# Two transformer blocks with several attention mixers, memory attention, FFN and PEER

A Trainium2 kernel in Tile, and a series of changes to it. Each change is traced through the code, then its result is given.

The kernel runs 512 rows of width 1024 through an attention mixer, memory attention and a feed-forward layer, then through `block2` and a routed `peer` layer. Up to `peer`, TensorE forms the products in PSUM banks handed out by `bank`, with eight banks split as three `mm`, two `lg`, two `pt` and one `pv`; ScalarE and VectorE evacuate them, and with GpSimd they normalise and mask. In `mixer2` the generator `gla` is advanced between the yields of the generator `window`, and both the `ps` of `window` and the output `ps` of `gla` accumulate in the single `pv` bank. Tiles of one tag take turns in a fixed number of slots, a tile receiving its slot at its first write. Tile derives all semaphores from the reads and writes, and `put_off` delays the transposes of a normalised row tile behind later matmuls.

## The inputs

The reference program's inputs, by name, type and shape:

~~~text
x: float32 [1, 512, 1024]
mem: float32 [1, 256, 1024]
w_in: float32 [1, 1024, 3080]
b_fgt: float32 [1, 8]
rel_bias: float32 [1, 8, 257]
g_fox_out: float32 [1, 512]
g_chk_out: float32 [1, 512]
w_out: float32 [1, 1024, 1024]
g_mix_pre: float32 [1, 1024]
g_mix_post: float32 [1, 1024]
g_mem_kv: float32 [1, 1024]
w_mq: float32 [1, 1024, 1024]
w_mk: float32 [1, 1024, 1024]
w_mv: float32 [1, 1024, 1024]
w_mo: float32 [1, 1024, 1024]
g_mem_pre: float32 [1, 1024]
g_mem_post: float32 [1, 1024]
w_ff1: float32 [1, 1024, 4096]
w_ff2: float32 [1, 4096, 1024]
g_ff_pre: float32 [1, 1024]
g_ff_post: float32 [1, 1024]
c_2: float32 [1, 1024]
w_ada_2: float32 [1, 1024, 6144]
b_ada_2: float32 [1, 6144]
norm1_w_2: float32 [1, 1024]
w_in_2: float32 [1, 1024, 2320]
attn_sinks_2: float32 [1, 8]
gla_gate_up_2: float32 [1, 16, 256]
gla_gate_bias_2: float32 [1, 256]
gla_norm_w_2: float32 [1, 128]
w_out_2: float32 [1, 1024, 1024]
norm2_w_2: float32 [1, 1024]
peer_wq_2: float32 [1, 1024, 2048]
peer_subkeys_2: float32 [1, 8, 2, 128, 128]
peer_u_2: float32 [1, 16384, 1024]
peer_v_2: float32 [1, 16384, 1024]
final_norm_w_2: float32 [1024]
~~~

## The kernel

This version passes the check below. Parts that the changes do not touch are left out, as marked.

~~~python
from contextlib import ExitStack
import numpy as np
import concourse.bass as bass
import concourse.tile as tile
from concourse import mybir
from concourse.masks import make_identity
F32 = mybir.dt.float32
F32R = mybir.dt.float32r
BF = mybir.dt.bfloat16
I32 = mybir.dt.int32
U32 = mybir.dt.uint32
AF = mybir.ActivationFunctionType
OP = mybir.AluOpType
AX = mybir.AxisListType
PSUM = bass.MemoryType.PSUM
S = 512
D = 1024
NT = S // 128
BIG = 1e30
EPS = 1e-6
class Cols:
    def __init__(self, pool, nt, tag="hT"):
        self.hi = pool.tile([128, nt, 8, 128], F32R, name=tag + "hi")
        self.lo = pool.tile([128, nt, 8, 128], F32R, name=tag + "lo")
    def tile(self, t, k):
        return tuple(x[:, t, k, :] for x in (self.hi, self.lo))
    def span(self, t0, t1, k):
        return tuple(x[:, t0:t1, k, :] for x in (self.hi, self.lo))
class Net:
    def __init__(self, tc, a, out):
        self.tc, self.nc, self.a, self.out = tc, tc.nc, a, out
    BANKS = {"mm": 3, "lg": 2, "pt": 2, "pv": 1}
    def bank(self, tag="mm"):
        return self.psum.tile([128, 512], F32, name=tag, bufs=self.BANKS[tag])
    def pools(self, c, wide, raw, hl, side=None):
        P = lambda name, bufs: c.enter_context(self.tc.tile_pool(reuse_waits="tile", name=name, bufs=bufs, side=side))
        return wide, P("wraw", raw), P("whl", hl)
    def weights(self, src, sub=None):
# ... lines 39 to 41 left out
        raw = raw_p.tile([128, wide], F32, name="wraw")[:, :r * c]
        self.load = nc.sync.dma_start(raw, src.rearrange("p a b -> p (a b)"))
        hi = hl_p.tile([128, wide], F32R, name="whi")[:, :r * c]
        lo = hl_p.tile([128, wide], F32R, name="wlo")[:, :r * c]
# ... lines 46 to 50 left out
    def mm3(self, ps, w, x, start, stop):
        mm = self.nc.tensor.matmul
        mm(ps, w[0], x[0], start=start, stop=False)
        mm(ps, w[0], x[1], start=False, stop=False)
        mm(ps, w[1], x[0], start=False, stop=stop)
    def rsq(self, ms):
        nc = self.nc
        v = self.small.tile([128, 1], F32, name="rv")
        nc.gpsimd.tensor_scalar(v, ms[:, 0:1], EPS, ms[:, 1:2], op0=OP.add, op1=OP.add)
        y = self.small.tile([128, 1], F32, name="ry")
        nc.gpsimd.tensor_tensor(y, v, self.mhalf, op=OP.pow)
        return y
    def bcast_row(self, pool, src, n, name, eng=None, **kw):
        t = pool.tile([128, n], F32, name=name, **kw)
        (eng or self.nc.gpsimd).dma_start(t, bass.AP(tensor=src.tensor, offset=src.offset, ap=[[0, 128], [1, n]]))
        return t
    def square(self, x, ms):
        junk = self.small.tile([128, 512], BF, name="junk", bufs=2)
        self.nc.scalar.activation(junk, x, AF.Square, scale=D ** -0.5, accum_out=ms)
    def norm(self, xt, g, shift=None, out=None, then=None):
        nc = self.nc
        ms = self.small.tile([128, 2], F32, name="ms")
# ... lines 73 to 75 left out
        h = self.row.tile([128, D], F32, name="rowt") if out is None else out
        for sl in ([slice(0, 512), slice(512, D)] if then else [slice(0, D)]):
            nc.vector.scalar_tensor_tensor(h[:, sl], xt[:, sl], r[:, 0:1], g[:, sl], op0=OP.mult, op1=OP.mult)
            if then:
                then(sl)
        if shift is not None:
            for eng, sl in ((nc.gpsimd, slice(0, 512)), (nc.vector, slice(512, D))):
                eng.tensor_add(h[:, sl], h[:, sl], shift[:, sl])
        return h
    def to_T(self, h, hT, t):
        nc = self.nc
        for half in range(2):
            pt = self.bank("pt").rearrange("p (a b) -> p a b", a=4)
            for i in range(4):
                d = half * 4 + i
                nc.tensor.transpose(pt[:, i, :], h[:, d * 128:(d + 1) * 128], self.ident)
            k = slice(half * 4, half * 4 + 4)
            nc.scalar.activation(hT.hi[:, t, k, :], pt, AF.Copy)
            nc.vector.tensor_sub(hT.lo[:, t, k, :], pt, hT.hi[:, t, k, :].bitcast(F32))
    def row_hl(self, hT, i, u):
        u = u.rearrange("p (t n) -> p t n", n=128)
        self.nc.scalar.activation(hT.hi[:, :, i, :], u, AF.Copy)
        self.nc.vector.tensor_sub(hT.lo[:, :, i, :], u, hT.hi[:, :, i, :].bitcast(F32))
    def proj_T(self, ws, x, nt, evacs, tags=("mm", "mm")):
        parts = len(ws)
        banks = [[self.bank(tags[n % len(tags)]) for _ in range(2)] for n in range(parts)]
# ... lines 102 to 112 left out
    def flush(self, keep=0):
        while len(self.put_off) > keep:
            self.put_off.pop(0)()
    def proj_rows(self, ws, x, nt, evac):
        for t in range(nt):
            ps = self.bank()
            for kc, w in enumerate(ws):
                n = w[0].shape[2]
                for kk in range(4):
                    k = kc * 4 + kk
                    self.mm3(ps[:, :n], x.tile(t, k), (w[0][:, kk, :], w[1][:, kk, :]), k == 0, k == 7)
            self.flush(1)
            evac(t, ps[:, :n])
    def post(self, ms, halves, xt):
        nc = self.nc
        r = self.rsq(ms)
        for i in range(2):
            sl = slice(i * 512, (i + 1) * 512)
            nc.vector.scalar_tensor_tensor(xt[:, sl], halves[i], r[:, 0:1], xt[:, sl], op0=OP.mult, op1=OP.add)
    def out_proj(self, src, hT, g, then):
        nc = self.nc
        w0 = [self.weights(src[0, 0]), self.weights(src[0, 1])]
        y0 = self.acc.tile([128, NT, 512], F32, name="y0")
        ms = self.small.tile([128, NT, 2], F32, name="msy", bufs=1)
        def first(t, ps):
            self.square(ps, ms[:, t, 0:1])
            nc.vector.tensor_mul(y0[:, t, :], ps, g[:, 0:512])
        self.proj_rows(w0, hT, NT, first)
        w1 = [self.weights(src[1, 0]), self.weights(src[1, 1])]
        def second(t, ps):
            self.square(ps, ms[:, t, 1:2])
            y = self.row.tile([128, D], F32, name="rowt")[:, 0:512]
            nc.vector.tensor_mul(y, ps, g[:, 512:])
            self.post(ms[:, t, :], (y0[:, t, :], y), self.x[:, t, :])
            then(t)
        self.proj_rows(w1, hT, NT, second)
    def softmax(self, p, w, negmax):
        nc = self.nc
        s = self.small.tile([128, 1], F32, name="sum")
        nc.scalar.activation(p, p, AF.Exp, bias=negmax, scale=-1.0, accum_out=s)
        r = self.small.tile([128, 1], F32, name="rsum")
        nc.vector.reciprocal(r, s)
        nc.vector.tensor_scalar(p, p, r[:, 0:1], None, op0=OP.mult)
    def p_T(self, ps, nb, pp):
        nc = self.nc
        pT = pp.tile([128, 8, 128], F32, name="pT", bufs=2)
        blocks = [p[:, n * 128:(n + 1) * 128] for p in ps for n in range(nb)]
        per = 4 if nb in (1, 2, 4) else 3
        for b0 in range(0, 2 * nb, per):
            group = blocks[b0:b0 + per]
            pt = self.bank("pt").rearrange("p (a b) -> p a b", a=4)
            for n, x in enumerate(group):
                nc.tensor.transpose(pt[:, n, :], x, self.ident)
            nc.scalar.activation(pT[:, b0:b0 + len(group), :], pt[:, 0:len(group), :], AF.Copy)
        return pT[:, 0:2 * nb, :].rearrange("p (j n) t -> p j n t", j=2)
    def attention_pair(self, q, k, v, i, addends, ps, pp):
        nc = self.nc
        rows = [slice(64 * j, 64 * j + 64) for j in range(2)]
        for t in range(NT):
            w = (t + 1) * 128
            lgs = [self.bank("lg") for _ in range(2)]
            for j in range(2):
                nc.tensor.matmul(lgs[j][:, :w], q[rows[j], t * 128:w], k[rows[j], 0:w], start=True, stop=True)
            pair = []
            for j in range(2):
                p = pp.tile([128, S], F32, name="p")
                nm = self.small.tile([128, 1], F32, name="nm")
                nc.vector.tensor_tensor_reduce(p[:, :w], lgs[j][:, :w], addends[j](t, w), 1.0, 3e38, OP.add, OP.min, nm)
                self.softmax(p[:, :w], w, nm[:, 0:1])
                pair.append(p)
            pT = self.p_T(pair, t + 1, pp)
            for st in range(t + 1):
                for j in range(2):
                    h = 2 * i + j
                    nc.tensor.matmul(ps[rows[j], t * 128:w], v[:, st, h * 64:(h + 1) * 64], pT[:, j, st, :],
                                     start=st == 0, stop=st == t)
    def add_square(self, y, sqs, n, pool):
        sq = pool.tile([128, S], F32, name="ysq", bufs=3)
        self.nc.scalar.activation(sq, y, AF.Square)
        if n in (0, 3):
            sqs.append(sq)
        else:
            self.nc.gpsimd.tensor_add(sqs[0], sqs[0], sq)
    def norm_yT(self, ys, sqs, g):
        nc = self.nc
        ms = self.bank("lg")
        for n, sq in enumerate(sqs):
            nc.tensor.matmul(ms, self.ones, sq, start=n == 0, stop=n == 1)
        r = self.neg_rsq(ms, 1.0 / 512)
        for n, y in enumerate(ys):
            nc.vector.scalar_tensor_tensor(y, y, g[:, n:n + 1], r, op0=OP.mult, op1=OP.mult)
    def mixer(self, hT):
        nc, a = self.nc, self.a
        with ExitStack() as c:
            big = c.enter_context(self.tc.tile_pool(reuse_waits="tile", name="mixbig", bufs=1))
            qkp = c.enter_context(self.tc.tile_pool(reuse_waits="tile", name="mixqk", bufs=4))
            pp = c.enter_context(self.tc.tile_pool(reuse_waits="tile", name="mixp", bufs=6))
            qk = {}
            v = {}
            def evac(name, ch):
                def f(m, ps):
                    n = name if name[1] == "q" else "k"
                    t = qk[name, ch * 2 + m] = qkp.tile([128, S], F32, name=n, bufs=5 if n == "k" else 4)
                    nc.scalar.activation(t, ps, AF.Copy, scale=-0.125 if name[1] == "q" else 1.0)
                return f
            def q_k(name, ch):
                w = self.weights(a["w_in_qk"][["fq", "fk", "cq", "ck"].index(name) * 2 + ch])
                self.proj_T([w], hT, NT, [evac(name, ch)])
            def val(name, i):
                v[name] = big.tile([128, NT, 512], F32, name=name)
                ws = [self.weights(a["w_in_v"][i, 0]), self.weights(a["w_in_v"][i, 1])]
                self.proj_rows(ws, hT, NT, lambda t, ps: nc.scalar.activation(v[name][:, t, :], ps, AF.Copy))
# ... lines 225 to 228 left out
            ct = big.tile([128, NT, 8], F32, name="ct")
            cs = big.tile([8, S], F32, name="cs")
# ... lines 231 to 234 left out
            gy = big.tile([128, 32], F32, name="gy")[:, 0:8]
# ... lines 236 to 238 left out
            def fox(i):
                def addend(h):
                    cb = self.bcast_row(pp, cs_d[h:h + 1, :], S, "hb", bufs=4)
                    def f(t, w):
                        b = pp.tile([128, S], F32, name="cbias", bufs=4)
                        nc.vector.tensor_scalar(b[:, :w], cb[:, :w], ct[:, t, h:h + 1], None, op0=OP.add)
                        nc.gpsimd.affine_select(out=b[:, w - 128:w], in_=b[:, w - 128:w], pattern=[[-1, 128]],
                                                compare_op=OP.is_ge, fill=BIG, base=0, channel_multiplier=1)
                        return b[:, :w]
                    return f
# ... lines 249 to 253 left out
            def chk(i):
                def addend(h):
                    b = pp.tile([128, S], F32, name="hb", bufs=4)
                    nc.gpsimd.dma_start(b, a["rel"][h])
                    nc.vector.tensor_scalar(b, b, -1.0, None, op0=OP.mult)
                    nc.gpsimd.memset(b[0:64, 448:512], BIG)
                    return lambda t, w: b[:, S - w:]
# ... lines 261 to 284 left out
    def forget(self, hT, cs, ct):
        nc, a = self.nc, self.a
        pool = self.row
        tile8 = lambda n, dt=F32: pool.tile([128, 8, 128], dt, name="rowt")
        wfr = self.small.tile([128, 8, 8], F32, name="wfr", bufs=1)
# ... lines 290 to 299 left out
        bf = self.small.tile([8, 1], F32, name="bf", bufs=1)
        nc.gpsimd.dma_start(bf, a["b_fgt"].rearrange("o h -> h o"))
        zz = pool.tile([8, 2, S], F32, name="rowt")
# ... lines 303 to 305 left out
        one = self.small.tile([8, 1], F32, name="one8", bufs=1)
# ... lines 307 to 312 left out
    def logsig(self, e, z):
        nc = self.nc
        nc.scalar.activation(e, z, AF.Abs)
        nc.scalar.activation(e, e, AF.Exp, scale=-1.0)
        nc.vector.tensor_scalar(e, e, 1.0, None, op0=OP.add)
        nc.scalar.activation(e, e, AF.Ln)
        nc.vector.scalar_tensor_tensor(z, z, 0.0, e, op0=OP.min, op1=OP.subtract)
    def mem_kv(self, mk_d, mv_d, between):
        nc, a = self.nc, self.a
        g = self.bcast_row(self.gain, a["g_mem_kv"], D, "gain", nc.sync)
        with ExitStack() as c:
            mp = c.enter_context(self.tc.tile_pool(reuse_waits="tile", name="memT", bufs=1))
            mT = Cols(mp, 2, tag="mT")
            for t in range(2):
                m = self.row.tile([128, D], F32, name="rowt")
                nc.sync.dma_start(m, a["mem"][0, t * 128:(t + 1) * 128, :])
                self.to_T(self.norm(m, g, None, m), mT, t)
            mk = mp.tile([128, 8, 256], F32, name="mk")
            mv = mp.tile([128, 2, D], F32, name="mv")
            def evac(ch):
                return lambda m, ps: nc.scalar.activation(mk[:, ch * 2 + m, :], ps, AF.Copy)
# ... lines 334 to 342 left out
    def mem_attention(self, hT, mk, mv):
        nc, a = self.nc, self.a
        with ExitStack() as c:
            big = c.enter_context(self.tc.tile_pool(reuse_waits="tile", name="memq", bufs=1))
            pp = c.enter_context(self.tc.tile_pool(reuse_waits="tile", name="memp", bufs=6))
            ptp = c.enter_context(self.tc.tile_pool(reuse_waits="tile", name="mempt", bufs=2))
            mq = big.tile([128, 8, S], F32, name="mq")
            def evac(ch):
                return lambda m, ps: nc.scalar.activation(mq[:, ch * 2 + m, :], ps, AF.Copy, scale=-1.0 / 16)
# ... lines 352 to 355 left out
            for h in range(4):
                pT = ptp.tile([128, 2, S], F32, name="mpT")
                for t in range(NT):
# ... lines 359 to 362 left out
                    nm = self.small.tile([128, 1], F32, name="nm")
                    nc.vector.tensor_reduce(nm, lg[:, 0:256], axis=AX.X, op=OP.min)
                    p = pp.tile([128, 256], F32, name="mp")
                    s = self.small.tile([128, 1], F32, name="sum")
                    nc.scalar.activation(p, lg[:, 0:256], AF.Exp, bias=nm[:, 0:1], scale=-1.0, accum_out=s)
                    r = self.small.tile([128, 1], F32, name="rsum")
# ... lines 369 to 381 left out
    def feed_forward(self, hT, g, side, then):
        nc, a = self.nc, self.a
        with ExitStack() as c:
            rp = c.enter_context(self.tc.tile_pool(reuse_waits="tile", name="ffr", bufs=2))
            tp = c.enter_context(self.tc.tile_pool(reuse_waits="tile", name="fft", bufs=3))
            ap = c.enter_context(self.tc.tile_pool(reuse_waits="tile", name="ffacc", bufs=1))
            y = ap.tile([128, NT, D], F32, name="ffy")
            ms = self.small.tile([128, NT, 2], F32, name="msy", bufs=1)
            for gr in range(8):
                r = (rp.tile([128, 4, S], F32R, name="rhi"), rp.tile([128, 4, S], F32R, name="rlo"))
                def evac(ch):
                    def f(m, ps):
                        u = tp.tile([128, S], F32, name="ffu")
                        nc.scalar.activation(u, ps, AF.Relu)
                        nc.scalar.activation(u, u, AF.Square)
                        nc.scalar.activation(r[0][:, ch * 2 + m, :], u, AF.Copy)
                        nc.vector.tensor_sub(r[1][:, ch * 2 + m, :], u, r[0][:, ch * 2 + m, :].bitcast(F32))
                    return f
# ... lines 400 to 402 left out
                else:
                    for ch in range(2):
                        self.proj_T(ws[ch:ch + 1], hT, NT, [evac(ch)])
                ws = [self.weights(a["w_ff2"][gr, half]) for half in range(2)]
                tiles = [(t, half) for half in range(2) for t in range(NT)]
                if gr == 7:
                    tiles.sort()
                for t, half in tiles:
                    w = ws[half]
                    ps = self.bank()
                    sl = slice(t * 128, (t + 1) * 128)
                    for k in range(4):
                        self.mm3(ps, (r[0][:, k, sl], r[1][:, k, sl]), (w[0][:, k, :], w[1][:, k, :]),
                                 k == 0, k == 3)
                    o = y[:, t, half * 512:(half + 1) * 512]
                    if gr == 0:
                        nc.vector.tensor_copy(o, ps)
                    else:
                        nc.vector.tensor_add(o, ps, o)
                    if gr == 7:
                        self.square(o, ms[:, t, half:half + 1])
                        (nc.vector if half else nc.gpsimd).tensor_mul(o, o, g[:, half * 512:(half + 1) * 512])
                        if half:
                            self.flush(1)
                            self.post(ms[:, t, :], (y[:, t, 0:512], o), self.x[:, t, :])
                            then(t)
                if gr == 1:
# ... lines 430 to 432 left out
    def modulation(self, mod, pool):
        nc, a = self.nc, self.a
        cs = pool.tile([128, 16], F32, name="cs")[:, 0:8]
        nc.gpsimd.dma_start(cs, a["c_2"].rearrange("o (k p) -> p (o k)", p=128))
        e = pool.tile([128, 16], F32, name="silu")[:, 0:8]
# ... lines 438 to 441 left out
        for n in range(6):
            acc = pool.tile([128, D], F32, name="macc")
            for q in range(4):
                w = pool.tile([128, 2048], F32, name="wada")
# ... lines 446 to 455 left out
            hi = self.row.tile([128, D], F32R, name="rowt")
            nc.scalar.activation(hi, acc, AF.Copy)
            lo = self.row.tile([128, D], F32R, name="rowt")
            nc.gpsimd.tensor_sub(lo, acc, hi.bitcast(F32))
            b = self.row.tile([1, D], F32, name="rowt")
# ... lines 461 to 469 left out
    def mod_row(self, mod, n, pool=None):
        return self.bcast_row(pool or self.gain, mod[n:n + 1, :], D, "gain")
    def gla(self, qT, kT, b, v, gnw, outs, big, pp):
        nc = self.nc
        for i in range(2):
            att = pp.tile([128, 2, NT, 128], F32, name="att", bufs=1)
            bi = b[:, i, :]
            for lev in range(-1, 7):
                if lev < 0:
                    ql, kl = qT[i], kT[i]
                else:
                    m = 1 << lev
                    e = pp.tile([128, S], F32, name="ge")
                    bv = bi.rearrange("p (n w) -> p n w", w=2 * m)
                    ev = e.rearrange("p (n w) -> p n w", w=2 * m)
                    nc.gpsimd.tensor_sub(ev, bv, bv[:, :, m - 1:m].to_broadcast([128, S // (2 * m), 2 * m]))
                    nc.scalar.activation(e, e, AF.Abs)
                    nc.scalar.activation(e, e, AF.Exp, scale=-1.0)
                    ql = pp.tile([128, S], F32, name="gql")
                    nc.vector.tensor_mul(ql, qT[i], e)
                    kl = pp.tile([128, S], F32, name="gkl")
                    nc.gpsimd.tensor_mul(kl, kT[i], e)
                pss = [self.bank("mm").rearrange("p (a b) -> p a b", a=NT) for _ in range(2)]
                for t in range(NT):
                    c = slice(t * 128, (t + 1) * 128)
                    for j in range(2):
                        r = slice(64 * j, 64 * j + 64)
                        nc.tensor.matmul(pss[j][:, t, :], kl[r, c], ql[r, c], start=True, stop=True)
                for j, ps in enumerate(pss):
                    if lev < 0:
                        nc.vector.tensor_mul(att[:, j], ps, self.ident[:, None, :].to_broadcast([128, NT, 128]))
                    else:
                        nc.vector.copy_predicated(
                            att[:, j], self.levmask[:, lev:lev + 1, :].to_broadcast([128, NT, 128]), ps)
                yield
            qb = pp.tile([128, S], F32, name="gql")
            nc.scalar.activation(qb, bi, AF.Exp)
            last = bi.rearrange("p (t w) -> p t w", w=128)[:, :, 127:128]
            dec = self.small.tile([128, NT], F32, name="dec", bufs=2)
            nc.scalar.activation(dec[:, :, None], last, AF.Exp)
            nc.vector.tensor_mul(qb, qb, qT[i])
            kd = pp.tile([128, S], F32, name="gkl")
            nc.vector.tensor_sub(kd.rearrange("p (t w) -> p t w", w=128), last.to_broadcast([128, NT, 128]),
                                 bi.rearrange("p (t w) -> p t w", w=128))
            nc.scalar.activation(kd, kd, AF.Exp)
            nc.gpsimd.tensor_mul(kd, kd, kT[i])
            states = pp.tile([128, NT, 128], F32, name="gst", bufs=1)
            kdT = pp.tile([128, NT - 1, 128], F32, name="ge")
            pt = self.bank("pt").rearrange("p (a b) -> p a b", a=4)
            for t in range(NT - 1):
                nc.tensor.transpose(pt[:, t, :], kd[:, t * 128:(t + 1) * 128], self.ident)
            nc.scalar.activation(kdT, pt[:, 0:NT - 1, :], AF.Copy)
            for t in range(NT - 1):
                ps = self.bank("pt")
# ... lines 524 to 533 left out
            for j in range(2):
# ... lines 535 to 537 left out
                for t in range(NT):
                    c = slice(t * 128, (t + 1) * 128)
                    if t:
                        nc.tensor.matmul(ps[:, c], states[r, t, :], qb[r, c], start=True, stop=False)
                    nc.tensor.matmul(ps[:, c], v[:, t, 128 + h * 128:128 + (h + 1) * 128], att[:, j, t, :],
                                     start=t == 0, stop=True)
                o = big.tile([128, S], F32, name=f"g{'qk'[j]}{i}")
                nc.scalar.activation(o, ps, AF.Copy)
                sq = pp.tile([128, S], F32, name="gkl")
                nc.scalar.activation(sq, o, AF.Square)
                ms = self.bank("lg")
                nc.tensor.matmul(ms, self.ones, sq, start=True, stop=True)
                nc.vector.scalar_tensor_tensor(o, o, gnw[:, 0:1], self.neg_rsq(ms, 1.0 / 128), op0=OP.mult, op1=OP.mult)
                outs.append(o)
                yield
    def silu_times(self, o, g, pp):
        nc = self.nc
        e = pp.tile([128, S], F32, name="ge")
        nc.scalar.activation(e, g, AF.Exp)
        nc.gpsimd.tensor_mul(o, o, g)
        nc.scalar.activation(e, e, AF.Ln, bias=self.one[:, 0:1])
        nc.scalar.activation(e, e, AF.Exp, scale=-1.0)
        nc.vector.tensor_mul(o, o, e)
    def neg_rsq(self, ms, scale):
        nc = self.nc
        vy = self.row.tile([128, 2, S], F32, name="rowt")
# ... lines 564 to 567 left out
        nc.vector.scalar_tensor_tensor(v, ms, EPS / scale, v, op0=OP.add, op1=OP.mult)
        nc.vector.scalar_tensor_tensor(y, v, -1.5, y, op0=OP.add, op1=OP.mult)
        return y
    def window(self, heads, qT, kT, v, sink, nsink, pp):
        nc = self.nc
        rows = [slice(64 * j, 64 * j + 64) for j in range(2)]
        for i in heads:
            ps = self.bank("pv")
            for t in range(NT):
                nb = min(t + 1, 2)
                w = nb * 128
                c = slice(t * 128, (t + 1) * 128)
                lgs = [self.bank("lg") for _ in range(2)]
                for j in range(2):
                    nc.tensor.matmul(lgs[j][:, :w], qT[i][rows[j], c], kT[rows[j], (t + 1) * 128 - w:(t + 1) * 128],
                                     start=True, stop=True)
                pt = self.bank("pt").rearrange("p (a b) -> p a b", a=4)
                for j in range(2):
                    h = i + 4 * j
                    p = pp.tile([128, 256], F32, name="wp", bufs=3)
                    mx = self.small.tile([128, 1], F32, name="mx")
                    nc.vector.tensor_tensor_reduce(p[:, :w], lgs[j][:, :w], self.wmask[:, 256 - w:], 1.0, 3e38,
                                                   OP.add, OP.min, mx)
                    nm = self.small.tile([128, 1], F32, name="nm")
                    nc.vector.tensor_scalar(nm, mx, nsink[:, h:h + 1], None, op0=OP.min)
                    s = self.small.tile([128, 1], F32, name="sum")
                    nc.scalar.activation(p[:, :w], p[:, :w], AF.Exp, bias=nm[:, 0:1], scale=-1.0, accum_out=s)
                    es = self.small.tile([128, 1], F32, name="es")
                    nc.scalar.activation(es, sink[:, h:h + 1], AF.Exp, bias=nm[:, 0:1])
                    nc.vector.tensor_add(s, s, es)
                    nc.vector.reciprocal(s, s)
                    nc.vector.tensor_scalar(p[:, :w], p[:, :w], s[:, 0:1], None, op0=OP.mult)
                    for n in range(nb):
                        nc.tensor.transpose(pt[:, j * nb + n, :], p[:, n * 128:(n + 1) * 128], self.ident)
                pT = pp.tile([128, 4, 128], F32, name="wpT")
                nc.scalar.activation(pT[:, 0:2 * nb, :], pt[:, 0:2 * nb, :], AF.Copy)
                for n in range(nb):
                    for j in range(2):
                        nc.tensor.matmul(ps[rows[j], c], v[:, t + 1 - nb + n, j * 64:j * 64 + 64], pT[:, j * nb + n, :],
                                         start=n == 0, stop=n == nb - 1)
                if t == NT - 1:
                    nc.scalar.activation(qT[i], ps, AF.Copy)
                yield
    def mixer2(self, hT):
        nc, a = self.nc, self.a
        with ExitStack() as c:
            big = c.enter_context(self.tc.tile_pool(reuse_waits="tile", name="m2big", bufs=1))
            pp = c.enter_context(self.tc.tile_pool(reuse_waits="tile", name="m2p", bufs=2))
            self.levmask = big.tile([128, 7, 128], U32, name="levmask")
            nc.gpsimd.dma_start(self.levmask, self.levmask_d)
            self.window_mask(big)
            kT = big.tile([128, S], F32, name="akT")
            lru = self.row.tile([16, S + 256], F32, name="rowt")
            lr, up = lru[:, 0:S], lru[:, S:]
            nc.gpsimd.dma_start(up, a["gla_gate_up_2"][0])
            gb = big.tile([128, 2], F32, name="gb")
            nc.gpsimd.dma_start(gb, a["gla_gate_bias_2"].rearrange("o (i p) -> p (o i)", p=128))
            sink = big.tile([128, 24], F32, name="sink")[:, 0:8]
# ... lines 626 to 628 left out
            def keep(names, scale=1.0):
                def evac(m, ps):
                    t = tiles[names[m]] = big.tile([128, S], F32, name=names[m])
                    nc.scalar.activation(t, ps, AF.Copy, scale=scale)
                return evac
            def proj(ch, *args):
                self.proj_T([self.weights(a["w_in_qk_2"][ch])], hT, NT, [keep(*args)])
            def k_lr(m, ps):
                if m == 0:
                    nc.scalar.activation(kT, ps, AF.Copy)
                else:
                    nc.scalar.activation(lr, ps[0:16, :], AF.Copy)
# ... lines 641 to 643 left out
            z = big.tile([128, 2, S], F32, name="b")
            scr = self.row.tile([128, 2, S], F32, name="rowt")
# ... lines 646 to 651 left out
            reset = self.row.tile([128, NT, 128], F32, name="rowt")
# ... lines 653 to 657 left out
            v = big.tile([128, NT, 640], F32, name="v2")
# ... lines 659 to 662 left out
            T = lambda p, n: [tiles[f"{p}{i}"] for i in range(n)]
            nsink = big.tile([128, 24], F32, name="nsink")[:, 0:8]
            nc.vector.tensor_scalar(nsink, sink, -1.0, None, op0=OP.mult)
            gnw = big.tile([128, 1], F32, name="gnw")
# ... lines 667 to 670 left out
            for h in range(2):
                if h:
                    proj(4, ("aq2", "aq3"), -0.125)
                for _ in self.window((2 * h, 2 * h + 1), T("aq", 2 * h + 2), kT, v, sink, nsink, pp):
                    next(gla)
                for _ in range(2):
                    next(gla)
# ... lines 678 to 688 left out
    def level_masks(self, out):
        nc = self.nc
        it = self.row.tile([128, 8, 128], I32, name="rowt")
# ... lines 692 to 695 left out
        ft = self.row.tile([128, 8, 128], F32, name="rowt")
# ... lines 697 to 700 left out
        ge = self.row.tile([128, 8, 128], F32, name="rowt")
        for lev in range(8):
            nc.vector.tensor_scalar(ge[:, lev, :], x, float(1 << lev), None, op0=OP.is_ge)
        mask = self.row.tile([128, 8, 128], U32, name="rowt")
        nc.vector.tensor_sub(mask[:, 0:7, :], ge[:, 0:7, :], ge[:, 1:8, :])
        nc.gpsimd.dma_start(out, mask[:, 0:7, :])
    def window_mask(self, pool):
        nc = self.nc
        self.wmask = pool.tile([128, 256], F32, name="wmask")
        nc.gpsimd.memset(self.wmask, 0.0)
        nc.gpsimd.affine_select(out=self.wmask[:, 0:128], in_=self.wmask[:, 0:128], pattern=[[1, 128]],
                                compare_op=OP.is_gt, fill=BIG, base=0, channel_multiplier=-1)
        nc.gpsimd.affine_select(out=self.wmask[:, 128:256], in_=self.wmask[:, 128:256], pattern=[[-1, 128]],
                                compare_op=OP.is_ge, fill=BIG, base=0, channel_multiplier=1)
    def top16(self, x, v, ix, pp, n):
        nc = self.nc
        nc.vector.max(v[:, 0:8], x)
        nc.vector.max_index(ix[:, 0:8], v[:, 0:8], x)
        y = pp.tile([128, n], F32, name=f"rest{n}")
        nc.vector.match_replace(y, v[:, 0:8], x, -3e38)
        nc.vector.max(v[:, 8:16], y)
        nc.vector.max_index(ix[:, 8:16], v[:, 8:16], y)
    def route(self, hT, psum, pk, sel, gates, fill):
        nc, a = self.nc, self.a
        sc0 = pk.tile([128, 16, 128], F32, name="sc0")
        with ExitStack() as c:
            big = c.enter_context(self.tc.tile_pool(reuse_waits="tile", name="rbig", bufs=1))
            pp = c.enter_context(self.tc.tile_pool(reuse_waits="tile", name="rp", bufs=2))
            n = NT - 1
            best = big.tile([128, n, 8, 16], F32, name="best")
            for h in range(8):
                v = pp.tile([128, n, 2, 16], F32, name="tv")
                ix = pp.tile([128, n, 2, 16], U32, name="ix")
                ws = [self.weights(a["peer_wq_2"][2 * h + two], nc.gpsimd) for two in range(2)]
                qs = [psum.tile([128, NT, 128], F32, name="q") for _ in range(2)]
# ... lines 736 to 740 left out
                for two in range(2):
                    m = 2 * h + two
                    skT = pp.tile([128, 128], F32, name="skT", bufs=4)
                    nc.gpsimd.dma_start(skT, a["peer_skT"][m])
                    qT = pp.tile([128, NT, 128], F32, name="qT")
                    nc.scalar.activation(qT, qs[two], AF.Copy)
                    ps = psum.tile([128, NT, 128], F32, name="sc")
                    for t in range(NT):
                        nc.tensor.matmul(ps[:, t, :], qT[:, t, :], skT, start=True, stop=True)
                    sc = pp.tile([128, n, 128], F32, name="sc")
# ... lines 751 to 758 left out
    def top_pairs(self, v, ix, n, best, sel, pp):
        nc = self.nc
        cand = pp.tile([128, n, 112], F32, name="cand")
# ... lines 762 to 765 left out
        pos = pp.tile([128, n, 16], U32, name="pos")
        for t in range(n):
            self.top16(cand[:, t, :], best[:, t, :], pos[:, t, :], pp, 112)
        u = pp.tile([128, 4, n, 16], U32, name="posu")
# ... lines 770 to 773 left out
        f = pp.tile([128, 5, n, 16], F32, name="posf")
        nc.vector.tensor_copy(f[:, 0:4], u)
        nc.vector.tensor_copy(f[:, 4], pos)
        ab = pp.tile([128, 2, n, 16], F32, name="posab")
# ... lines 778 to 780 left out
        ixf = pp.tile([128, n, 2, 16], BF, name="ixf")
        nc.vector.tensor_copy(ixf, ix)
        oh = pp.tile([128, 2, n * 16, 16], BF, name="oh")
# ... lines 784 to 790 left out
    def soften(self, best, gates, n):
# ... lines 792 to 796 left out
        s = self.small.tile([128, n * 8], F32, name=f"gsum{n}", bufs=1)
# ... lines 798 to 800 left out
    def spread(self, sel, gates, psum, g, fill):
        nc = self.nc
        with ExitStack() as c:
            pp = c.enter_context(self.tc.tile_pool(reuse_waits="tile", name="sp", bufs=2))
            for t in range(1, NT):
                pt = psum.tile([128, 4, 128], F32, name="q")
# ... lines 807 to 809 left out
                st = pp.tile([128, 3, 128], F32, name="selT")
                nc.vector.tensor_copy(st, pt[:, 0:3, :])
                for b in range(8):
                    out = pp.tile([128, 128, 16], F32, name="gst")
                    for q in range(4):
                        c0 = b * 16 + q * 4
                        io = self.iotaf[:, None, :].to_broadcast([128, 4, 128])
                        oi = pp.tile([128, 4, 128], F32, name="oi", bufs=4)
# ... lines 818 to 820 left out
                        oj = pp.tile([128, 4, 128], F32, name="oj", bufs=4)
                        nc.vector.tensor_tensor(oj, st[:, 1, c0:c0 + 4, None].to_broadcast([128, 4, 128]), io,
                                                op=OP.is_equal)
                        ps = psum.tile([128, 4, 128], F32, name="g")
# ... lines 825 to 829 left out
    def sparse(self, h2, sc0, sel, gates, pp, rp, y):
        nc, a = self.nc, self.a
        best = rp.tile([128, 1, 8, 16], F32, name="best0", bufs=1)
        ei = []
        def tops():
            for h in range(8):
                v = rp.tile([128, 1, 2, 16], F32, name="tv")
                ix = rp.tile([128, 1, 2, 16], U32, name="ix")
# ... lines 838 to 842 left out
                e = rp.tile([128, 2, 16], F32, name="ef")
# ... lines 844 to 846 left out
                ei.append(rp.tile([128, 2, 16], I32, name="ei", bufs=8))
# ... lines 848 to 850 left out
        hid = rp.tile([128, 128], F32, name="hid", bufs=1)
        def rows_of(n, k):
            r = pp.tile([128, D], F32, name="rows")
            nc.gpsimd.indirect_dma_start(out=r, out_offset=None, in_=a["peer_v_2" if n else "peer_u_2"],
                                         in_offset=bass.IndirectOffsetOnAxis(ap=ei[k // 16][:, n, k % 16:k % 16 + 1],
                                                                             axis=0))
            return r
# ... lines 858 to 876 left out
    def peer(self, hT, h2d, x4d, mod):
        nc, a, tc = self.nc, self.a, self.tc
        DT = S - 128
        KEPT, EARLY = 8, 40
# ... lines 881 to 883 left out
        with ExitStack() as c:
            P = lambda name, bufs, **kw: c.enter_context(tc.tile_pool(reuse_waits="tile", name=name, bufs=bufs, **kw))
# ... lines 886 to 890 left out
            sel = keep.tile([128, NT, 2, 128], F32, name="sel")
            gates = keep.tile([128, NT, 128], F32, name="gates")
            y = keep.tile([128, D], F32, name="ysparse")
            h2t = keep.tile([128, D], F32, name="h2t")
# ... lines 895 to 899 left out
            def hid(limit=128):
# ... lines 901 to 906 left out
                ps = hid_ps.tile([128, DT], F32, name="hidT")
# ... lines 908 to 911 left out
                t = (kept_p if j < KEPT else away_p if aside else hs_p).tile([128, DT], F32, name="aside" if aside else "hs")
# ... lines 913 to 917 left out
            def early(n):
                for _ in range(n):
                    hid(EARLY)
            with ExitStack() as c2:
                psum = c2.enter_context(tc.tile_pool(reuse_waits="tile", name="rpsum", bufs=2, space=PSUM))
# ... lines 923 to 928 left out
            outs = [[outs_p.tile([128, 512], F32, name=f"o{t}{half}") for half in range(2)] for t in range(NT - 1)]
            c3 = c.enter_context(ExitStack())
            rows_p = c3.enter_context(tc.tile_pool(reuse_waits="tile", name="prows", bufs=5))
            r0 = c3.enter_context(tc.tile_pool(reuse_waits="tile", name="r0", bufs=2))
# ... lines 933 to 935 left out
            def load_g(n, parts):
                if n not in gjs:
                    gjs[n] = ga_p.tile([128, DT // 16, 8, 16], F32, name="gj", bufs=2)
                for q in parts:
                    b = slice(q * part, (q + 1) * part)
                    nc.sync.dma_start(gjs[n][:, b], g[b, :, n * 8:n * 8 + 8, :].rearrange("b i j t -> i b j t"))
            def back(p):
                if p < 128 and KEPT <= order[p] < EARLY:
                    i = order[p]
                    hs[i] = back_p.tile([128, DT], F32, name="back")
                    nc.sync.dma_start(hs[i], away[i - KEPT])
            def out(p):
# ... lines 948 to 957 left out
                ah = ga_p.tile([128, DT], F32R, name="ah")
                nc.scalar.activation(ah, x, AF.Copy)
                al = ga_p.tile([128, DT], F32R, name="al")
# ... lines 961 to 973 left out
            def step():
                nonlocal n_u, done
                n_u += 1
                with tc.issue_after(self.lo.ins):
                    while done < n_u * 7 // 5:
                        next(work, None)
                        done += 1
# ... lines 981 to 995 left out
            for t in range(NT):
                xt = fin.tile([128, D], F32, name="fx")
                nc.gpsimd.dma_start(xt, x4d[t])
                o = fin.tile([128, D], F32, name="fo", bufs=2)
# ... lines 1000 to 1004 left out
    def block2(self, mod, hT):
        nc, a, tc = self.nc, self.a, self.tc
        with ExitStack() as c:
            oT = self.mixer2(hT)
            accp = c.enter_context(tc.tile_pool(reuse_waits="tile", name="acc2", bufs=1))
            g1 = self.mod_row(mod, 2, accp)
            s2 = accp.tile([128, D], F32, name="scale2")
# ... lines 1012 to 1017 left out
            pad = self.ctx.enter_context(tc.tile_pool(reuse_waits="tile", name="pad", bufs=1, side="right"))
            pad.tile([128, 24], F32, name="pad")
# ... lines 1020 to 1023 left out
            def half(n):
                sl = slice(n * 512, (n + 1) * 512)
                def f(t, ps):
                    y = self.row.tile([128, D], F32, name="rowt")[:, 0:512]
                    nc.vector.tensor_mul(y, ps, g1[:, sl])
                    (nc.vector if n else nc.gpsimd).tensor_add(self.x[:, t, sl], self.x[:, t, sl], y)
                    if n:
                        fin(t)
                return f
            def fin(t):
                h = self.norm(self.x[:, t, :], s2, sh)
                self.put_off.append(lambda: self.to_T(h, hT, t))
                if t == 0:
                    nc.gpsimd.dma_start(h2d, h)
                nc.gpsimd.dma_start(x4d[t], self.x[:, t, :])
# ... lines 1039 to 1043 left out
    def build(self, ctx):
        tc, nc, a = self.tc, self.nc, self.a
        self.ctx, self.put_off = ctx, []
        P = lambda name, bufs, **kw: ctx.enter_context(tc.tile_pool(reuse_waits="tile", name=name, bufs=bufs, **kw))
        self.const = P("const", 1)
        self.small = P("small", 4)
        self.hT = Cols(P("hT", 1), NT)
        with ExitStack() as c:
            args = self.before_peer(c)
        self.peer(*args)
    def before_peer(self, ctx):
        tc, nc, a = self.tc, self.nc, self.a
        P = lambda name, bufs, **kw: ctx.enter_context(tc.tile_pool(reuse_waits="tile", name=name, bufs=bufs, **kw))
# ... lines 1057 to 1061 left out
        self.ident = const.tile([128, 128], F32, name="ident")
        make_identity(nc, self.ident)
        ones = self.row.tile([128, 128], F32, name="rowt")
        nc.gpsimd.memset(ones, 1.0)
        self.ones_r = const.tile([128, 128], F32R, name="ones")
# ... lines 1067 to 1069 left out
        self.one = const.tile([128, 1], F32, name="one")
        nc.vector.memset(self.one, 1.0)
        self.eps = const.tile([128, 1], F32, name="eps")
        nc.vector.memset(self.eps, EPS)
        self.mhalf = const.tile([128, 1], F32, name="mhalf")
        nc.vector.memset(self.mhalf, -0.5)
        const.tile([128, 8], F32, name="pad")
        ii = self.row.tile([128, 128], I32, name="rowt")
        nc.gpsimd.iota(ii, pattern=[[1, 128]], base=0, channel_multiplier=0)
        self.iotaf = const.tile([128, 128], F32, name="iotaf")
        const.tile([128, 24], F32, name="pad2")
        nc.vector.tensor_copy(self.iotaf, ii)
        def gain(name):
            return self.bcast_row(self.gain, a[name], D, "gain")
        def normed(gname, hT):
            g = gain(gname)
            def then(t):
                h = self.norm(self.x[:, t, :], g)
                self.put_off.append(lambda: self.to_T(h, hT, t))
            return then
# ... lines 1090 to 1092 left out
        with tc.tile_pool(reuse_waits="tile", name="xin", bufs=4) as xin:
            def first():
                g = gain("g_mix_pre")
                for t in range(NT):
                    xt = xin.tile([128, D], F32, name="xin")
                    nc.sync.dma_start(xt, a["x"][0, t * 128:(t + 1) * 128, :])
                    self.to_T(self.norm(xt, g, None, xt), hT, t)
            self.mem_kv(mk_d, mv_d, first)
        yT = self.mixer(hT)
        self.x = P("x", 1).tile([128, NT, D], F32, name="x")
        nc.gpsimd.dma_start(self.x, a["x"][0].rearrange("(t p) d -> p t d", p=128))
        with ExitStack() as c1:
            keep = c1.enter_context(tc.tile_pool(reuse_waits="tile", name="b1keep", bufs=1))
            self.acc = c1.enter_context(tc.tile_pool(reuse_waits="tile", name="acc", bufs=1))
            mk = keep.tile([128, 8, 256], F32, name="mk")
            nc.gpsimd.dma_start(mk, mk_d)
            mv = keep.tile([128, 2, D], F32, name="mv")
# ... lines 1110 to 1116 left out
        with ExitStack() as c1:
            mp = c1.enter_context(tc.tile_pool(reuse_waits="tile", name="mod1", bufs=1))
            mod = tc.dram_tile([6, D], F32, name="mod")
            self.levmask_d = tc.dram_tile([128, 7, 128], U32, name="levmask_d")
            s1 = mp.tile([128, D], F32, name="scale1")
            sh = []
            def then(t):
                if t == 0:
                    n1 = self.row.tile([128, D], F32, name="rowt")
                    w = a["norm1_w_2"]
                    nc.gpsimd.dma_start(n1, bass.AP(tensor=w.tensor, offset=w.offset, ap=[[0, 128], [1, D]]))
                    nc.vector.scalar_tensor_tensor(s1, self.mod_row(mod, 1), 1.0, n1, op0=OP.add, op1=OP.mult)
                    sh.append(self.mod_row(mod, 0))
                h = self.norm(self.x[:, t, :], s1, sh[0])
                self.put_off.append(lambda: self.to_T(h, hT2, t))
            self.feed_forward(hT, gain("g_ff_post"), self.modulation(mod, mp), then)
        return (*self.block2(mod, hT2), mod)
def stat(w):
    n = w.shape[1]
    return np.ascontiguousarray(w.reshape(8, 128, n // 256, 256).transpose(2, 1, 0, 3))
def rows(w):
    n = w.shape[1]
    return np.ascontiguousarray(w.reshape(2, 4, 128, n // 512, 512).transpose(3, 0, 2, 1, 4))
# ... lines 1140 to 1183 left out
def kernel(**inputs):
# ... lines 1185 to 1188 left out
    a = {n: nc.dram_tensor(n, v.shape, mybir.dt.from_np(v.dtype), kind="ExternalInput").ap()
         for n, v in arrays.items()}
    out = nc.dram_tensor("out", (1, S, D), F32, kind="ExternalOutput").ap()
# ... lines 1192 to 1197 left out
~~~

## The check

Each version is built for the chip and then run in the instruction-level simulator with its race detector on. The run must end, and the outputs must be finite and agree with the reference within bounds. A version can fail by a data race (a PSUM bank conflict among them), a semaphore race, a deadlock, NaN or inf, wrong values, a read of memory that it has not written, or a refusal by the build. The simulator fills memory that was never written with NaN and refuses most reads of bytes that still belong to an earlier tile. Tile gives a tile its slot at its first write; tiles of one tag take their slots in the order in which the code first writes them, while other ready work may be reordered; a deadlock over slots is found when the kernel is built.

## Change 1, to the kernel above

~~~diff
--- before.py
+++ after.py
@@ -56,7 +56,7 @@
     def rsq(self, ms):
         nc = self.nc
         v = self.small.tile([128, 1], F32, name="rv")
-        nc.gpsimd.tensor_scalar(v, ms[:, 0:1], EPS, ms[:, 1:2], op0=OP.add, op1=OP.add)
+        self.first.tensor_scalar(v, ms[:, 0:1], EPS, ms[:, 1:2], op0=OP.add, op1=OP.add)
         y = self.small.tile([128, 1], F32, name="ry")
         nc.gpsimd.tensor_tensor(y, v, self.mhalf, op=OP.pow)
         return y
@@ -79,7 +79,7 @@
             if then:
                 then(sl)
         if shift is not None:
-            for eng, sl in ((nc.gpsimd, slice(0, 512)), (nc.vector, slice(512, D))):
+            for eng, sl in ((self.first, slice(0, 512)), (nc.vector, slice(512, D))):
                 eng.tensor_add(h[:, sl], h[:, sl], shift[:, sl])
         return h
     def to_T(self, h, hT, t):
@@ -407,6 +407,7 @@
                 tiles = [(t, half) for half in range(2) for t in range(NT)]
                 if gr == 7:
                     tiles.sort()
+                    self.first = nc.vector
                 for t, half in tiles:
                     w = ws[half]
                     ps = self.bank()
@@ -421,7 +422,7 @@
                         nc.vector.tensor_add(o, ps, o)
                     if gr == 7:
                         self.square(o, ms[:, t, half:half + 1])
-                        (nc.vector if half else nc.gpsimd).tensor_mul(o, o, g[:, half * 512:(half + 1) * 512])
+                        nc.vector.tensor_mul(o, o, g[:, half * 512:(half + 1) * 512])
                         if half:
                             self.flush(1)
                             self.post(ms[:, t, :], (y[:, t, 0:512], o), self.x[:, t, :])
@@ -1026,7 +1027,7 @@
                 def f(t, ps):
                     y = self.row.tile([128, D], F32, name="rowt")[:, 0:512]
                     nc.vector.tensor_mul(y, ps, g1[:, sl])
-                    (nc.vector if n else nc.gpsimd).tensor_add(self.x[:, t, sl], self.x[:, t, sl], y)
+                    nc.vector.tensor_add(self.x[:, t, sl], self.x[:, t, sl], y)
                     if n:
                         fin(t)
                 return f
@@ -1044,6 +1045,7 @@
     def build(self, ctx):
         tc, nc, a = self.tc, self.nc, self.a
         self.ctx, self.put_off = ctx, []
+        self.first = nc.gpsimd
         P = lambda name, bufs, **kw: ctx.enter_context(tc.tile_pool(reuse_waits="tile", name=name, bufs=bufs, **kw))
         self.const = P("const", 1)
         self.small = P("small", 4)
~~~

The change moves the first step of `rsq`, half of `norm`'s shift add and two elementwise steps in `feed_forward` and `block2` from `nc.gpsimd` to `nc.vector`, partly through a new attribute `self.first`. Two things are to be checked: whether `self.first` is bound before every call of `rsq` and `norm`, and whether the `rowt` and `small` slots can still be released in the order their tiles are first written.

`build` executes `self.first = nc.gpsimd` before it calls `before_peer` and `peer`, from which the calls of `norm` and `post` are reached. `feed_forward` rebinds it to `nc.vector` at `gr == 7`, ahead of that group's `post` and `then(t)`. The operands `ms`, `v`, `h`, `shift`, `o`, `g`, `y` and `self.x` are SBUF tiles, which both engines reach. `rsq` mixes the immediate `EPS` with the pointer `ms[:, 1:2]`; the Trainium skill's page on Vector scalar operands gives both forms. The name is bound and usable at each call.

In `rsq`, `v` is last read by the `pow` line and `y` by the scaling that follows, so one tile per tag is live against four `small` slots. In `block2`, `y` is last read by `tensor_add`, before `fin` reaches `h`. An `h` waits in `put_off`, but `self.flush(1)` before each evacuation leaves at most one older `h`. Two `rowt` slots suffice for these tiles, and `modulation` already needs three, for `hi`, `lo` and `b`. Every release precedes, in code order, the first write that needs it.

Verdict: it passes the check.

Result: the version passed the check.

## Change 2, on top of change 1

~~~diff
--- before.py
+++ after.py
@@ -673,9 +673,9 @@
                 if h:
                     proj(4, ("aq2", "aq3"), -0.125)
                 for _ in self.window((2 * h, 2 * h + 1), T("aq", 2 * h + 2), kT, v, sink, nsink, pp):
-                    next(gla)
-                for _ in range(2):
-                    next(gla)
+                    next(gla, None)
+            for _ in gla:
+                pass
             for h in range(2):
                 names = (f"gg{2 * h}", f"gg{2 * h + 1}")
                 proj(5 + h, names, -1.0)
~~~

The change drops the two extra `gla` steps after each `window` pass, lets `next(gla, None)` run out, and drains the rest of `gla` after both passes. Two things are to be checked: whether every entry of `outs` is complete before the gate loop uses it, and whether `window` can release its `pv` bank without waiting, through the `lg` slots, on a `gla` output step placed between its yields.

For each `i`, `gla` yields after eight levels and after two outputs: 20 steps and four `outs.append(o)`. Each `window` call yields 2 × 4 = 8 times, so the passes draw steps 1–8 and 9–16, and `for _ in gla` draws 17–20. That loop stands before the gate loop, so all four entries are complete there.

Steps 9 and 10 are outputs of `i` = 0, and they fall after `t` = 0 and `t` = 1 of head 2. That head's `ps` was first written at `t` = 0 and is read out only under `if t == NT - 1`. `pv` has one slot, so the output `ps` of step 9 waits for `window`.

Behind that `ps` come `o`, `sq` and then `ms = self.bank("lg")`. The `lgs` of `window` at `t` = 1 follow `ms` in code, and one tag is first written in code order, so they wait for `ms`. The circle closes: the held `pv` needs `t` = 1 to 3, these need `lgs`, `lgs` need `ms`, `ms` needs `gla`'s `ps`, and that needs the held `pv`.

Verdict: it deadlocks.

Result: the version deadlocked.

~~~text
DeadlockException: Deadlock detected!
Tile gain_8931 (needed by I-8932, InstDMACopy from kernel.py::65) is waiting for a slot of tag 'gain' (without tag= or offset=, a tile's tag is its name) of pool 'gain' (bufs=2); all of that tag's slots are held by gain_8926, gain_8928.
Tile att_8337 (needed by I-8348, InstTensorTensor from kernel.py::501) is waiting for a slot of tag 'att' (without tag= or offset=, a tile's tag is its name) of pool 'm2p' (bufs=1); all of that tag's slots are held by att_7666.
Tile whi_8955 (needed by I-8957, InstActivation from kernel.py::48) is waiting for a slot of tag 'whi' (without tag= or offset=, a tile's tag is its name) of pool 'whl' (bufs=3); all of that tag's slots are held by whi_8756, whi_8830, whi_8947.
[cut]
~~~

## Change 3, to the kernel above

~~~diff
--- before.py
+++ after.py
@@ -474,47 +474,54 @@
         for i in range(2):
             att = pp.tile([128, 2, NT, 128], F32, name="att", bufs=1)
             bi = b[:, i, :]
-            for lev in range(-1, 7):
-                if lev < 0:
-                    ql, kl = qT[i], kT[i]
-                else:
-                    m = 1 << lev
-                    e = pp.tile([128, S], F32, name="ge")
-                    bv = bi.rearrange("p (n w) -> p n w", w=2 * m)
-                    ev = e.rearrange("p (n w) -> p n w", w=2 * m)
-                    nc.gpsimd.tensor_sub(ev, bv, bv[:, :, m - 1:m].to_broadcast([128, S // (2 * m), 2 * m]))
-                    nc.scalar.activation(e, e, AF.Abs)
-                    nc.scalar.activation(e, e, AF.Exp, scale=-1.0)
-                    ql = pp.tile([128, S], F32, name="gql")
-                    nc.vector.tensor_mul(ql, qT[i], e)
-                    kl = pp.tile([128, S], F32, name="gkl")
-                    nc.gpsimd.tensor_mul(kl, kT[i], e)
-                pss = [self.bank("mm").rearrange("p (a b) -> p a b", a=NT) for _ in range(2)]
+            ps = [self.bank("mm").rearrange("p (a b) -> p a b", a=NT) for _ in range(2)]
+            for t in range(NT):
+                c = slice(t * 128, (t + 1) * 128)
+                for j in range(2):
+                    r = slice(64 * j, 64 * j + 64)
+                    nc.tensor.matmul(ps[j][:, t, :], kT[i][r, c], qT[i][r, c], start=True, stop=True)
+            for j in range(2):
+                nc.vector.tensor_mul(att[:, j], ps[j], self.ident[:, None, :].to_broadcast([128, NT, 128]))
+            yield
+            for lev in range(7):
+                m = 1 << lev
+                n = S // (2 * m)
+                halves = lambda x: [x.rearrange("p (n h w) -> p n h w", h=2, w=m)[:, :, h, :] for h in range(2)]
+                e = pp.tile([128, S], F32, name="ge", bufs=3)
+                w = pp.tile([128, S], F32, name="gw", bufs=3)
+                (b0, b1), (e0, e1), (w0, w1) = halves(bi), halves(e), halves(w)
+                mid = b0[:, :, m - 1:m].to_broadcast([128, n, m])
+                nc.gpsimd.tensor_sub(e0, mid, b0)
+                nc.vector.tensor_sub(e1, b1, mid)
+                nc.scalar.activation(e, e, AF.Exp)
+                nc.vector.tensor_mul(w0, halves(kT[i])[0], e0)
+                nc.vector.tensor_mul(w1, halves(qT[i])[1], e1)
+                pss = [self.bank("mm")[:, 0:256].rearrange("p (a b) -> p a b", a=NT) for _ in range(2)]
                 for t in range(NT):
                     c = slice(t * 128, (t + 1) * 128)
                     for j in range(2):
                         r = slice(64 * j, 64 * j + 64)
-                        nc.tensor.matmul(pss[j][:, t, :], kl[r, c], ql[r, c], start=True, stop=True)
-                for j, ps in enumerate(pss):
-                    if lev < 0:
-                        nc.vector.tensor_mul(att[:, j], ps, self.ident[:, None, :].to_broadcast([128, NT, 128]))
-                    else:
-                        nc.vector.copy_predicated(
-                            att[:, j], self.levmask[:, lev:lev + 1, :].to_broadcast([128, NT, 128]), ps)
+                        nc.tensor.matmul(pss[j][:, t, :].rearrange("p (n w) -> p n w", w=m), w[r, c],
+                                         halves(w[r, c])[1], start=True, stop=True)
+                mask = halves(self.levmask[:, lev, :])[1][:, None].to_broadcast([128, NT, 64 // m, m])
+                for j in range(2):
+                    nc.vector.copy_predicated(
+                        att[:, j].rearrange("p t (n h w) -> p t n h w", h=2, w=m)[:, :, :, 1, :], mask,
+                        pss[j].rearrange("p t (n w) -> p t n w", w=m))
                 yield
-            qb = pp.tile([128, S], F32, name="gql")
+            qb = pp.tile([128, S], F32, name="gw", bufs=3)
             nc.scalar.activation(qb, bi, AF.Exp)
             last = bi.rearrange("p (t w) -> p t w", w=128)[:, :, 127:128]
             dec = self.small.tile([128, NT], F32, name="dec", bufs=2)
             nc.scalar.activation(dec[:, :, None], last, AF.Exp)
             nc.vector.tensor_mul(qb, qb, qT[i])
-            kd = pp.tile([128, S], F32, name="gkl")
+            kd = pp.tile([128, S], F32, name="gw", bufs=3)
             nc.vector.tensor_sub(kd.rearrange("p (t w) -> p t w", w=128), last.to_broadcast([128, NT, 128]),
                                  bi.rearrange("p (t w) -> p t w", w=128))
             nc.scalar.activation(kd, kd, AF.Exp)
             nc.gpsimd.tensor_mul(kd, kd, kT[i])
             states = pp.tile([128, NT, 128], F32, name="gst", bufs=1)
-            kdT = pp.tile([128, NT - 1, 128], F32, name="ge")
+            kdT = pp.tile([128, NT - 1, 128], F32, name="ge", bufs=3)
             pt = self.bank("pt").rearrange("p (a b) -> p a b", a=4)
             for t in range(NT - 1):
                 nc.tensor.transpose(pt[:, t, :], kd[:, t * 128:(t + 1) * 128], self.ident)
@@ -543,7 +550,7 @@
                                      start=t == 0, stop=True)
                 o = big.tile([128, S], F32, name=f"g{'qk'[j]}{i}")
                 nc.scalar.activation(o, ps, AF.Copy)
-                sq = pp.tile([128, S], F32, name="gkl")
+                sq = pp.tile([128, S], F32, name="gw", bufs=3)
                 nc.scalar.activation(sq, o, AF.Square)
                 ms = self.bank("lg")
                 nc.tensor.matmul(ms, self.ones, sq, start=True, stop=True)
@@ -552,7 +559,7 @@
                 yield
     def silu_times(self, o, g, pp):
         nc = self.nc
-        e = pp.tile([128, S], F32, name="ge")
+        e = pp.tile([128, S], F32, name="ge", bufs=3)
         nc.scalar.activation(e, g, AF.Exp)
         nc.gpsimd.tensor_mul(o, o, g)
         nc.scalar.activation(e, e, AF.Ln, bias=self.one[:, 0:1])
~~~

The change computes each level of `gla` on half blocks, with decayed keys and queries packed into one tile `w`, and merges only the second-half columns into `att`. Two things are to be checked: whether every pair that `self.levmask` selects joins a `w0` key to a `w1` query at matching positions of `mask`, `pss` and `att`, and whether three `gw` slots serve `w`, `qb`, `kd` and `sq`.

`mid` is `b` at the last first-half column of each 2m block, so after `Exp` a `w0` key times a `w1` query carries exp(b_q − b_k). The kernel above decays both sides by exp(−|b − mid|) under the same mask, which, where `b` falls along the row, gives that causal factor for a key in the first half and a query in the second half of one block, while pairs within one half in general get another factor. The mask's ones therefore lie there, and first-half columns need no merge. `halves(w[r, c])[1]`, `mask`, the `pss` view and the `att` view at index 1 all order a tile's 64 columns as [64 // m, m]. The four `start=True` matmuls fill 256 columns; `start` clears bits, not data, as the Trainium skill's PSUM page states. `w0` and `w1` fill all of `w`.

`gw` has three slots. Each `w` ends at its level's matmuls. `qb` stays through both outputs, `kd` ends at its transposes and each `sq` at the `ms` matmul, so `kd` and the two `sq` pass through the remaining two slots. Every release stands earlier in code. One yield plus seven keeps eight level steps.

Verdict: it passes the check.

Result: the version passed the check.

## Change 4, to the kernel above

~~~diff
--- before.py
+++ after.py
@@ -489,13 +489,12 @@
                     nc.vector.tensor_mul(ql, qT[i], e)
                     kl = pp.tile([128, S], F32, name="gkl")
                     nc.gpsimd.tensor_mul(kl, kT[i], e)
-                pss = [self.bank("mm").rearrange("p (a b) -> p a b", a=NT) for _ in range(2)]
-                for t in range(NT):
-                    c = slice(t * 128, (t + 1) * 128)
-                    for j in range(2):
-                        r = slice(64 * j, 64 * j + 64)
-                        nc.tensor.matmul(pss[j][:, t, :], kl[r, c], ql[r, c], start=True, stop=True)
-                for j, ps in enumerate(pss):
+                for j in range(2):
+                    r = slice(64 * j, 64 * j + 64)
+                    ps = self.bank("lg").rearrange("p (a b) -> p a b", a=NT)
+                    for t in range(NT):
+                        c = slice(t * 128, (t + 1) * 128)
+                        nc.tensor.matmul(ps[:, t, :], kl[r, c], ql[r, c], start=True, stop=True)
                     if lev < 0:
                         nc.vector.tensor_mul(att[:, j], ps, self.ident[:, None, :].to_broadcast([128, NT, 128]))
                     else:
~~~

The change makes `gla` form its level products one head at a time, each in an `lg` bank consumed before the next head's, instead of two `mm` banks together. Two things are to be checked: whether the two `lg` banks can always pass on in first-write order among `gla`'s `ps` and `ms` and `window`'s `lgs`, and whether `ql` and `kl` keep their slots until both heads' matmuls have read them.

`lg` has two banks. In `window` both `lgs` of a `t` are written, and each is read by its `tensor_tensor_reduce` before the `yield`. A level step of `gla` then writes one `ps`, reads it with `tensor_mul` or `copy_predicated`, and only then writes the second. `mixer2` draws eight steps inside each `window` call, which are the eight levels of one `i`, and two more after it, which are the outputs with `ms`. `ms` is read by `neg_rsq` in its own step. So each `lg` tile's reads precede, in code, the first write two tiles later, and no level step touches `pv`, which `window` holds. The code order is itself a schedule without a circle.

`kl[r, c]` and `ql[r, c]` are read by four matmuls for `j` = 0 and four for `j` = 1, so both tiles stay live through the second head. Their two slots each let the next level begin while these are read; the level after that needs this level's release, and its eight matmuls come first in code. The one new slot that the second head's matmuls need is an `lg` bank, released earlier in code.

Verdict: it passes the check.

Result: the version passed the check.

## Change 5, on top of change 4

~~~diff
--- before.py
+++ after.py
@@ -569,23 +569,21 @@
         return y
     def window(self, heads, qT, kT, v, sink, nsink, pp):
         nc = self.nc
-        rows = [slice(64 * j, 64 * j + 64) for j in range(2)]
         for i in heads:
             ps = self.bank("pv")
-            for t in range(NT):
-                nb = min(t + 1, 2)
-                w = nb * 128
-                c = slice(t * 128, (t + 1) * 128)
-                lgs = [self.bank("lg") for _ in range(2)]
-                for j in range(2):
-                    nc.tensor.matmul(lgs[j][:, :w], qT[i][rows[j], c], kT[rows[j], (t + 1) * 128 - w:(t + 1) * 128],
+            for j in range(2):
+                h = i + 4 * j
+                r = slice(64 * j, 64 * j + 64)
+                pT = pp.tile([128, NT, 256], F32, name="wpT", bufs=1)
+                for t in range(NT):
+                    k0 = max(0, t - 1) * 128
+                    w = (t + 1) * 128 - k0
+                    lg = self.bank("lg")
+                    nc.tensor.matmul(lg[:, :w], qT[i][r, t * 128:(t + 1) * 128], kT[r, k0:k0 + w],
                                      start=True, stop=True)
-                pt = self.bank("pt").rearrange("p (a b) -> p a b", a=4)
-                for j in range(2):
-                    h = i + 4 * j
                     p = pp.tile([128, 256], F32, name="wp", bufs=3)
                     mx = self.small.tile([128, 1], F32, name="mx")
-                    nc.vector.tensor_tensor_reduce(p[:, :w], lgs[j][:, :w], self.wmask[:, 256 - w:], 1.0, 3e38,
+                    nc.vector.tensor_tensor_reduce(p[:, :w], lg[:, :w], self.wmask[:, 256 - w:], 1.0, 3e38,
                                                    OP.add, OP.min, mx)
                     nm = self.small.tile([128, 1], F32, name="nm")
                     nc.vector.tensor_scalar(nm, mx, nsink[:, h:h + 1], None, op0=OP.min)
@@ -596,17 +594,20 @@
                     nc.vector.tensor_add(s, s, es)
                     nc.vector.reciprocal(s, s)
                     nc.vector.tensor_scalar(p[:, :w], p[:, :w], s[:, 0:1], None, op0=OP.mult)
-                    for n in range(nb):
-                        nc.tensor.transpose(pt[:, j * nb + n, :], p[:, n * 128:(n + 1) * 128], self.ident)
-                pT = pp.tile([128, 4, 128], F32, name="wpT")
-                nc.scalar.activation(pT[:, 0:2 * nb, :], pt[:, 0:2 * nb, :], AF.Copy)
-                for n in range(nb):
-                    for j in range(2):
-                        nc.tensor.matmul(ps[rows[j], c], v[:, t + 1 - nb + n, j * 64:j * 64 + 64], pT[:, j * nb + n, :],
-                                         start=n == 0, stop=n == nb - 1)
-                if t == NT - 1:
-                    nc.scalar.activation(qT[i], ps, AF.Copy)
-                yield
+                    pt = self.bank("pt").rearrange("p (a b) -> p a b", a=4)
+                    for n in range(w // 128):
+                        nc.tensor.transpose(pt[:, n, :], p[:, n * 128:(n + 1) * 128], self.ident)
+                    flat = pT.rearrange("p t w -> p (t w)")
+                    nc.scalar.activation(flat[:, t * 256 + 128 - w:t * 256 + 128] if t else flat[:, 0:128],
+                                         pt[:, 0:w // 128, :].rearrange("p a b -> p (a b)"), AF.Copy)
+                    yield
+                for t in range(NT):
+                    c = slice(t * 128, (t + 1) * 128)
+                    vc = slice(j * 64, j * 64 + 64)
+                    if t:
+                        nc.tensor.matmul(ps[r, c], v[:, t - 1, vc], pT[:, t - 1, 128:256], start=True, stop=False)
+                    nc.tensor.matmul(ps[r, c], v[:, t, vc], pT[:, t, 0:128], start=t == 0, stop=True)
+            nc.scalar.activation(qT[i], ps, AF.Copy)
     def mixer2(self, hT):
         nc, a = self.nc, self.a
         with ExitStack() as c:
@@ -671,9 +672,9 @@
                 if h:
                     proj(4, ("aq2", "aq3"), -0.125)
                 for _ in self.window((2 * h, 2 * h + 1), T("aq", 2 * h + 2), kT, v, sink, nsink, pp):
-                    next(gla)
-                for _ in range(2):
-                    next(gla)
+                    next(gla, None)
+            for _ in gla:
+                pass
             for h in range(2):
                 names = (f"gg{2 * h}", f"gg{2 * h + 1}")
                 proj(5 + h, names, -1.0)
~~~

The change makes `window` handle one head at a time, delaying its value products until four tiles of `pT` are filled, and drains `gla` after both passes. Two things are to be checked: whether `window`'s `ps` and `gla`'s output banks can be first written and released without a cycle through `pv` and `lg`, and whether each `pT` half holds the probabilities for the `v` tile it multiplies.

A `window` call now yields 2 heads × 2 `j` × 4 `t` = 16 times. A head's `ps` is first written only after its four `j` = 0 yields and is copied to `qT[i]` after its `j` = 1 products. `gla`'s outputs are steps 9, 10, 19 and 20. Steps 9 and 10 fall at the first two `j` = 0 yields of head 1, after head 0's copy; 19 and 20 fall at the last two `j` = 0 yields of head 2, after head 1's copy. At all four, `window` holds no written `pv`, and the output is copied to `o` before `window` writes its own. Each `lg` tile is read within its own step, so no circle forms; all four outputs exist before the drain.

For `t` = 0 the copy fills `pT[:, 0, 0:128]`. For later `t` it fills `flat` from 256t − 128 to 256t + 128: key tile `t - 1` lands in `pT[:, t - 1, 128:256]`, key tile `t` in `pT[:, t, 0:128]`. The products pair these with `v[:, t - 1, vc]` and `v[:, t, vc]`. The last 128 columns are neither written nor read. The one `wpT` slot is released by these products, which precede the next `pT` in code.

Verdict: it passes the check.

Result: the version passed the check.

## Change 6, on top of change 5

~~~diff
--- before.py
+++ after.py
@@ -153,38 +153,30 @@
         r = self.small.tile([128, 1], F32, name="rsum")
         nc.vector.reciprocal(r, s)
         nc.vector.tensor_scalar(p, p, r[:, 0:1], None, op0=OP.mult)
-    def p_T(self, ps, nb, pp):
-        nc = self.nc
-        pT = pp.tile([128, 8, 128], F32, name="pT", bufs=2)
-        blocks = [p[:, n * 128:(n + 1) * 128] for p in ps for n in range(nb)]
-        per = 4 if nb in (1, 2, 4) else 3
-        for b0 in range(0, 2 * nb, per):
-            group = blocks[b0:b0 + per]
-            pt = self.bank("pt").rearrange("p (a b) -> p a b", a=4)
-            for n, x in enumerate(group):
-                nc.tensor.transpose(pt[:, n, :], x, self.ident)
-            nc.scalar.activation(pT[:, b0:b0 + len(group), :], pt[:, 0:len(group), :], AF.Copy)
-        return pT[:, 0:2 * nb, :].rearrange("p (j n) t -> p j n t", j=2)
+    def p_T(self, p, nb, pp):
+        nc = self.nc
+        pt = self.bank("pt").rearrange("p (a b) -> p a b", a=4)
+        for j in range(nb):
+            nc.tensor.transpose(pt[:, j, :], p[:, j * 128:(j + 1) * 128], self.ident)
+        pT = pp.tile([128, 4, 128], F32, name="pT", bufs=4)
+        nc.scalar.activation(pT[:, 0:nb, :], pt[:, 0:nb, :], AF.Copy)
+        return pT
     def attention_pair(self, q, k, v, i, addends, ps, pp):
         nc = self.nc
-        rows = [slice(64 * j, 64 * j + 64) for j in range(2)]
         for t in range(NT):
             w = (t + 1) * 128
-            lgs = [self.bank("lg") for _ in range(2)]
             for j in range(2):
-                nc.tensor.matmul(lgs[j][:, :w], q[rows[j], t * 128:w], k[rows[j], 0:w], start=True, stop=True)
-            pair = []
-            for j in range(2):
+                rows = slice(64 * j, 64 * j + 64)
+                lg = self.bank("lg")
+                nc.tensor.matmul(lg[:, :w], q[rows, t * 128:w], k[rows, 0:w], start=True, stop=True)
                 p = pp.tile([128, S], F32, name="p")
                 nm = self.small.tile([128, 1], F32, name="nm")
-                nc.vector.tensor_tensor_reduce(p[:, :w], lgs[j][:, :w], addends[j](t, w), 1.0, 3e38, OP.add, OP.min, nm)
+                nc.vector.tensor_tensor_reduce(p[:, :w], lg[:, :w], addends[j](t, w), 1.0, 3e38, OP.add, OP.min, nm)
                 self.softmax(p[:, :w], w, nm[:, 0:1])
-                pair.append(p)
-            pT = self.p_T(pair, t + 1, pp)
-            for st in range(t + 1):
-                for j in range(2):
-                    h = 2 * i + j
-                    nc.tensor.matmul(ps[rows[j], t * 128:w], v[:, st, h * 64:(h + 1) * 64], pT[:, j, st, :],
+                pT = self.p_T(p, t + 1, pp)
+                h = 2 * i + j
+                for st in range(t + 1):
+                    nc.tensor.matmul(ps[rows, t * 128:w], v[:, st, h * 64:(h + 1) * 64], pT[:, st, :],
                                      start=st == 0, stop=st == t)
     def add_square(self, y, sqs, n, pool):
         sq = pool.tile([128, S], F32, name="ysq", bufs=3)
~~~

The change makes `attention_pair` take logits, softmax, transposes and value products one head at a time, with `p_T` returning a single head's `pT` from four smaller slots. Two things are to be checked: whether each head's `start` flags leave the other head's sums in `ps` intact, and whether the `lg`, `pt` and `pT` slots can be released in the order their tiles are first written.

Head `j` writes `ps[rows, t * 128:w]` on 64 partitions, which are two quadrants: 0–63 for `j` = 0 and 64–127 for `j` = 1. The Trainium skill's PSUM page says that a first matmul clears the written-bits of the whole bank on the quadrants it writes, and leaves the data. A `start` for one head therefore never reaches the other head's quadrants. Within a head, the `t + 1` matmuls of one column block run with `start` only at `st == 0`, and the block is finished before the next `t` clears its bits. Both heads' sums stay intact.

Each pass writes one `lg`, read by its `tensor_tensor_reduce`; then one `pt`, filled by at most four transposes of 128 columns (512 in all, one bank) and read by the `Copy`; then one `pT`, read by `t + 1` matmuls. All these reads precede the next pass in code, against two, two and four slots, so each release comes in turn. Only `pT[:, 0:nb, :]` is written, and `st` stops at `nb - 1`, so no unwritten block is read.

Verdict: it passes the check.

Result: the version passed the check.
